# A change to a kernel

A Trainium2 kernel in raw Bass. Each change is traced through the code before it is run; then its result is given, and at the end why.

## The inputs

From the reference program:

~~~python
D_MODEL = 2048
BATCH = 1
SEQ = 512
DEPTH = 1
HEAD_DIM = 128
MIX_WIDTH = D_MODEL
N_RET_HEADS = MIX_WIDTH // HEAD_DIM // 2
N_DIFF_HEADS = MIX_WIDTH // HEAD_DIM // 2
RET_DK = HEAD_DIM
RET_DV = HEAD_DIM
RET_WIDTH = N_RET_HEADS * RET_DV
DIFF_DQK = HEAD_DIM // 2
DIFF_DV = HEAD_DIM
DIFF_WIDTH = N_DIFF_HEADS * DIFF_DV
D_FF = 4 * D_MODEL
RET_CHUNK = 128
Q_BLOCK = 128
ROPE_THETA = 500000.0
RET_THETA = 10000.0
DIFF_ROT_DIM = DIFF_DQK // 4
NORM_EPS = 1e-6
GN_EPS = 1e-5
IN_SPLITS = (RET_WIDTH, RET_WIDTH, RET_WIDTH, RET_WIDTH,
             N_DIFF_HEADS * 2 * DIFF_DQK, N_DIFF_HEADS * 2 * DIFF_DQK, DIFF_WIDTH)
IN_WIDTH = sum(IN_SPLITS)
kernel_name = "hybrid_retention_diffattn_block"
_drawn_inputs = setup_inputs
def setup_inputs(seed: int = 0) -> dict:
    key = jax.random.key(seed)
    ks = jax.random.split(key, 18)
    f32 = jnp.float32
    x = jax.random.normal(ks[0], (BATCH, SEQ, D_MODEL), f32)
    c = jax.random.normal(ks[1], (BATCH, D_MODEL), f32)
    w_ada = jax.random.normal(ks[2], (DEPTH, D_MODEL, 6 * D_MODEL), f32) * (0.5 * D_MODEL ** -0.5)
    b_ada = jax.random.normal(ks[3], (DEPTH, 6 * D_MODEL), f32) * 0.02
    norm1_w = 1.0 + 0.05 * jax.random.normal(ks[4], (DEPTH, D_MODEL), f32)
    norm2_w = 1.0 + 0.05 * jax.random.normal(ks[5], (DEPTH, D_MODEL), f32)
    w_in = jax.random.normal(ks[6], (DEPTH, D_MODEL, IN_WIDTH), f32) * D_MODEL ** -0.5
    ret_gn_w = 1.0 + 0.05 * jax.random.normal(ks[7], (DEPTH, RET_WIDTH), f32)
    diff_lq1 = 0.1 * jax.random.normal(ks[8], (DEPTH, DIFF_DQK), f32)
    diff_lk1 = 0.1 * jax.random.normal(ks[9], (DEPTH, DIFF_DQK), f32)
    diff_lq2 = 0.1 * jax.random.normal(ks[10], (DEPTH, DIFF_DQK), f32)
    diff_lk2 = 0.1 * jax.random.normal(ks[11], (DEPTH, DIFF_DQK), f32)
    diff_subln_w = 1.0 + 0.05 * jax.random.normal(ks[12], (DEPTH, DIFF_WIDTH), f32)
    w_out = jax.random.normal(ks[13], (DEPTH, MIX_WIDTH, D_MODEL), f32) * MIX_WIDTH ** -0.5
    w_mlp1 = jax.random.normal(ks[14], (DEPTH, D_MODEL, D_FF), f32) * D_MODEL ** -0.5
    w_mlp2 = jax.random.normal(ks[15], (DEPTH, D_FF, D_MODEL), f32) * D_FF ** -0.5
    final_norm_w = 1.0 + 0.05 * jax.random.normal(ks[16], (D_MODEL,), f32)
    return {"x": x, "c": c, "w_ada": w_ada, "b_ada": b_ada, "norm1_w": norm1_w,
            "norm2_w": norm2_w, "w_in": w_in, "ret_gn_w": ret_gn_w,
            "diff_lq1": diff_lq1, "diff_lk1": diff_lk1, "diff_lq2": diff_lq2,
            "diff_lk2": diff_lk2, "diff_subln_w": diff_subln_w, "w_out": w_out,
            "w_mlp1": w_mlp1, "w_mlp2": w_mlp2, "final_norm_w": final_norm_w}
def setup_inputs(seed=0):
    import zlib
    import numpy as np
    out = dict(_drawn_inputs(seed))
    spreads = {}
    factors = {'norm1_w': 3.733,
     'ret_gn_w': 8.0,
     'diff_lq1': 5.977,
     'diff_lk1': 64.0,
     'diff_lq2': 64.0,
     'diff_subln_w': 32.2,
     'norm2_w': 8.0,
     'diff_lk2': 8.0}
    for name, (base, spread) in spreads.items():
        noise = np.random.default_rng([zlib.crc32(name.encode()), seed]).standard_normal(out[name].shape)
        drawn = base * np.exp(spread * noise) if base else spread * noise
        out[name] = __import__('jax').numpy.asarray(drawn.astype(out[name].dtype))
    for name, factor in factors.items():
        out[name] = (out[name] * factor).astype(out[name].dtype)
    return out
~~~

## The kernel

This version passes the check below. Parts that the changes do not touch are left out, as marked.

~~~python
from contextlib import ExitStack
import numpy as np
import concourse.bass as bass
from concourse import mybir
F32 = mybir.dt.float32
F32R = mybir.dt.float32r
BF16 = mybir.dt.bfloat16
ALU = mybir.AluOpType
ACT = mybir.ActivationFunctionType
AX_X = mybir.AxisListType.X
P128 = 128
D = 2048
TOK = 512
KT = D // P128
TB = TOK // P128
HD = 128
NRET = 8
NDIF = 8
DQK = HD // 2
FF = 4 * D
HALF = D // 2
NORM_EPS = 1e-6
GN_EPS = 1e-5
LAM_INIT = 0.8 - 0.6
QK_SCALE = float(DQK) ** -0.5
# ... lines 26 to 29 left out
BLOCKS = 8
CHUNK = BLOCKS * P128
NRAW = 4
NW = 2
NADA = 4
NADA_1 = 6
MLP_GROUPS = FF // P128 // BLOCKS
EARLY = 4
FIRST = KT
C_DIF = FIRST + 6 * EARLY + 8 * (NRET - 1 - EARLY)
C_OUT = C_DIF + 6 * NDIF
C_MLP = C_OUT + 2 * KT
PER_GROUP = 4 * BLOCKS
# ... lines 43 to 48 stand in the diff
    return Count(A_RET + 2 * (COLS_6 * (h - 1) if h <= EARLY else C_LAST))
ADA_6 = (0, 1, 1, 2, 0, 1)
ADA_8 = (1,) * 8
ADA_LAST = (0, 1, 1, 2, 0, 0)
COLS_6, COLS_8, COLS_LAST = sum(ADA_6), sum(ADA_8), sum(ADA_LAST)
# ... lines 54 to 57 left out
K_GROUPS = ((0,),) + tuple((k, k + 1) for k in range(1, KT - 1, 2)) + ((KT - 1,),)
GROUP_OF = {k: g for g, ks in enumerate(K_GROUPS) for k in ks}
# ... lines 60 to 62 left out
STRIP = [0, 512, 896, 1152]
STRIPS = 1280
ROWS = [0, 128, 384, 768]
V_B1, V_B, V_N1, V_N2, V_FIN, V_HEAD = 0, 32, 96, 112, 128, 144
N_VEC = 160
class Count:
    def __init__(self, base, *terms):
        self.base, self.terms = base, terms
    def __add__(self, n):
        return Count(self.base + n, *self.terms)
    def value(self, per=1, add=0):
        total = self.base // per + add
        for factor, register in self.terms:
            assert factor % per == 0
            total = (factor // per) * register + total
        return total
    def place(self, ring):
        assert all(factor % ring == 0 for factor, _ in self.terms)
        return self.base % ring
    def above(self, n):
        return bool(self.terms) or self.base >= n
# ... lines 84 to 99 left out
def block_kernel(nc, x_t, c, ada, weights, vecs, lams, rot, decay, ident_in, mask_in, out):
    with ExitStack() as ctx:
        def sb(name, shape, dt=F32):
            return ctx.enter_context(nc.sbuf_tensor(name, shape, dt))
        def sem(name):
            return ctx.enter_context(nc.semaphore(name))
        raw = sb("raw", [P128, NRAW, CHUNK])
        w_hi = sb("w_hi", [P128, NW, CHUNK], F32R)
        w_lo = sb("w_lo", [P128, NW, CHUNK], F32R)
        act_hi = sb("act_hi", [P128, KT, TOK], F32R)
        act_lo_at = ExitStack()
        act_lo = act_lo_at.enter_context(nc.sbuf_tensor("act_lo", [P128, KT, TOK], F32R))
        act_lo_at.close()
        rows_out = sb("rows_out", [P128, TB, D])
        xy = sb("xy", [P128, KT, TOK])
# ... lines 115 to 119 left out
        ident = ident_r[:].bitcast(F32)
        ln_shift = sb("ln_shift", [P128, 1])
        minus_half = sb("minus_half", [P128, TB])
        mod1 = sb("mod1", [P128, KT, 2])
        modr = sb("modr", [P128, 4, KT])
        amul = sb("amul", [P128, 2, KT])
# ... lines 126 to 129 left out
        tok_v = sb("tok_v", [P128, TB])
        tok_r = sb("tok_r", [P128, TB])
# ... lines 132 to 143 left out
        sq, sq_head, ve = in_turn([("sq", pair, F32)], [("sq_head", row, F32), ("ve", row, F32)])
        hf, o_sb, sq_hi = in_turn([("hf", pair, F32)], [("o_sb", row, F32), ("sq_hi", row, F32R)])
        _, v_lo, rot_a, rot_b = in_turn([("rot_0", row, F32), ("v_lo", row, F32R)],
                                        [("rot_a", row, F32), ("rot_b", row, F32)])
        ssq, rs0 = in_turn([("ssq", row, F32)], [("rs0", row, F32)])
        r_all, rs1 = in_turn([("r_all", row, F32)], [("rs1", row, F32)])
        sq_lo = sb("sq_lo", row, F32R)
        ssq, rs0, r_all, rs1 = ssq[:], rs0[:], r_all[:], rs1[:]
# ... lines 152 to 156 left out
        def sbh(name, shape, dt=F32):
            return heads.enter_context(nc.sbuf_tensor(name, shape, dt))
# ... lines 159 to 188 left out
        u_hi = sb("u_hi", [P128, BLOCKS, TOK], F32R)
        u_lo = sb("u_lo", [P128, BLOCKS, TOK], F32R)
        relu = sb("relu", [P128, 2, TOK])
        usq = sb("usq", [P128, 2, TOK])
        bank = [ctx.enter_context(nc.psum_tensor(f"bank{i}", [P128, TOK], F32)) for i in range(8)]
        ps_a, ps_b, ps_c, ps_d = bank[4:8]
# ... lines 195 to 199 left out
        x_landed = [sem(f"x_landed{i}") for i in range(KT // 2)]
        hi_ready, lo_ready, chunk_done = sem("hi_ready"), sem("lo_ready"), sem("chunk_done")
        const_ready, setup_ready = sem("const_ready"), sem("setup_ready")
        silu_ready, dot_done = sem("silu_ready"), sem("dot_done")
        mod_summed, mod_ready, scale_ready = sem("mod_summed"), sem("mod_ready"), sem("scale_ready")
        modr_summed, modr_ready = sem("modr_summed"), sem("modr_ready")
        lam_dotted, lam_exped, lam_ready = sem("lam_dotted"), sem("lam_exped"), sem("lam_ready")
        sq_ready, ssq_ready = sem("sq_ready"), sem("ssq_ready")
        mean_done, tok_v_ready, tok_r_ready = sem("mean_done"), sem("tok_v_ready"), sem("tok_r_ready")
        spread_done, r_all_ready = sem("spread_done"), sem("r_all_ready")
        hf_ready, h_ready = sem("hf_ready"), sem("h_ready")
        act_hi_ready, act_ready = sem("act_hi_ready"), sem("act_ready")
        q_read, k_read, q_ready, k_ready = sem("q_read"), sem("k_read"), sem("q_ready"), sem("k_ready")
        v_ready, gate_ready, y_ret_ready = sem("v_ready"), sem("gate_ready"), sem("y_ret_ready")
        v_summed, v_mean_ready = sem("v_summed"), sem("v_mean_ready")
        scores_done, scores2_done, strips_ready = sem("scores_done"), sem("scores2_done"), sem("strips_ready")
        v_turned, v_tok_ready = sem("v_turned"), sem("v_tok_ready")
        o_done, o_ready = sem("o_done"), sem("o_ready")
        sq_head_ready, var_done, ve_ready = sem("sq_head_ready"), sem("var_done"), sem("ve_ready")
        ln_ready, rs0_ready, rs_ready = sem("ln_ready"), sem("rs0_ready"), sem("rs_ready")
        newton, half_ready, turned = sem("newton"), sem("half_ready"), sem("turned")
        rotated_hi, rotated = sem("rotated_hi"), sem("rotated")
        wide_read = sem("wide_read")
        v_hi_ready, sq_lo_ready = sem("v_hi_ready"), sem("sq_lo_ready")
        y_part_ready, y_dif_ready, root_gated = sem("y_part_ready"), sem("y_dif_ready"), sem("root_gated")
        top_ready, ntop_ready, prob_ready = sem("top_ready"), sem("ntop_ready"), sem("prob_ready")
        top2_ready, ntop2_ready, prob2_ready = sem("top2_ready"), sem("ntop2_ready"), sem("prob2_ready")
        rtotal_ready, r_first_ready = sem("rtotal_ready"), sem("r_first_ready")
# ... lines 228 to 233 stand in the diff
        block = ctx.enter_context(nc.Block())
        @block.sync
        def _(sp):
            def load_raw(s):
                r = s.place(NRAW)
                before = s + -NRAW
                if not s.terms and before.base in WHOLE:
                    sp.wait_ge(chunk_done, before.base + 1)
# ... lines 242 to 244 left out
            def load_ada(a):
                r = ada_place(a)[0]
                ring = NADA if a.above(A_RET) else NADA_1
                if a.above(ring):
                    sp.wait_ge(dot_done, a.value(1, 1 - ring))
                sp.dma_start(ada_at(r), ada[a.value()]).then_inc(ada_landed[r], 16)
            def load_phase(h, s0, slots):
                part = 0
# ... lines 253 to 281 left out
            for s in range(C_OUT, C_MLP):
                if C_OUT + 4 <= s < C_OUT + 12:
                    p = s - C_OUT - 4
                    sp.wait_ge(act_ready, KT + 2 * p + 2)
                    sp.dma_start(xy[:, 2 * p:2 * p + 2], x_t[:, 2 * p:2 * p + 2]).then_inc(x_landed[p], 16)
                load_raw(Count(s))
                m = (s - C_OUT - 4) // 2
                if s % 2 == C_OUT % 2 and 4 <= m < 12:
                    for a in range(4):
                        load_ada(Count(A_RET + 2 * C_GATE2 + 4 * (m - 4) + a))
            with sp.Fori(0, (N_CHUNKS - C_MLP) // 4) as i:
                for j in range(4):
                    load_raw(Count(C_MLP + j, (4, i)))
            for tb in range(TB):
                if tb < 3:
                    sp.wait_ge(scaled_v, tb + 1)
                else:
                    sp.wait_ge(scaled_s, 1)
                sp.dma_start(out[tb * P128:(tb + 1) * P128, :], rows_out[:, tb]).then_inc(out_written, 16)
# ... lines 301 to 325 stand in the diff
                pe.wait_ge(h_ready, WHOLE.index(k) + 1)
                for i in range(BLOCKS):
                    mm = pe.matmul(bank[i][:], raw[:, k % NRAW, i * P128:(i + 1) * P128], xy[:, k],
# ... lines 329 to 349 stand in the diff
                return pe.matmul(acc, stationary[1], moving[0], start=False, stop=stop)
            def exact_turn(acc, hi, lo):
                pe.matmul(acc, hi, ident_r[:], start=True, stop=False)
                return pe.matmul(acc, lo, ident_r[:], start=False, stop=True)
            def ret_scores(hp):
                pe.wait_ge(q_ready, hp + 1)
                pe.wait_ge(k_ready, hp + 1)
                for jb, (acc, at) in enumerate([(ps_a, 0), (ps_b, 0), (ps_c, 0), (ps_c, 256)]):
                    n = TOK - jb * P128
                    keys = slice(jb * P128, (jb + 1) * P128)
                    mm = exact_product(acc[:, at:at + n], (k_hi[:, keys], k_lo[:, keys]),
                                       (q_hi[:, jb * P128:], q_lo[:, jb * P128:]))
                mm.then_inc(scores_done, 1)
            def dif_scores(hp, blocks, done):
                for ib, banks, at in blocks:
                    n = (ib + 1) * P128
                    queries = slice(ib * P128, (ib + 1) * P128)
                    for i, (q, k) in enumerate(((q_hi, k_hi), (q_hi, k_lo), (q_lo, k_hi))):
                        for comp, acc in enumerate(banks):
                            rows = slice(comp * DQK, (comp + 1) * DQK)
                            mm = pe.matmul(acc[:, at:at + n], q[rows, queries], k[rows, 0:n], start=i == 0, stop=i == 2)
                mm.then_inc(done, 1)
# ... lines 372 to 379 left out
            def turn_v(hp):
                pe.wait_ge(v_ready, hp + 1)
                for tb in range(TB):
                    tokens = slice(tb * P128, (tb + 1) * P128)
                    mm = exact_turn(ps_d[:, tokens], v_hi[:, tokens], v_lo[:, tokens])
                mm.then_inc(v_turned, 1)
            def turn_diff(hp):
                pe.wait_ge(diff_ready, hp - NRET + 1)
                for jb, (acc, at) in enumerate([(ps_a, 0), (ps_b, 0), (ps_c, 0), (ps_c, 256)]):
                    for ib in range(jb, TB):
                        to = at + (ib - jb) * P128
                        mm = pe.transpose(acc[:, to:to + P128],
                                          prob[:, 0, ROWS[ib] + jb * P128:ROWS[ib] + (jb + 1) * P128], ident)
                mm.then_inc(diff_turned, 1)
            def head_out(hp):
                pe.wait_ge(strips_ready, hp + 1)
                pe.wait_ge(v_tok_ready, hp + 1)
                for jb in range(TB):
                    mm = pe.matmul(ps_a[:, jb * P128:], v_tok[:, jb], strips[:, STRIP[jb]:STRIP[jb] + TOK - jb * P128],
                                   start=(jb == 0), stop=(jb == TB - 1), skip_group_check=True)
                mm.then_inc(o_done, 1)
# ... lines 401 to 409 left out
            def project(h, s0, slots, stage):
                for j in range(slots):
                    late = j == 0 and stage is ret_stage
# ... lines 413 to 415 left out
                        pe.wait_ge((q_read, k_read, v_ready, gate_ready)[j // 2], h)
                    tile_chunk(s0 + j, j // 2, j % 2)
                    if late:
                        if isinstance(h, int) and h == 1:
# ... lines 420 to 426 stand in the diff
                    whole_chunk(k)
                else:
                    first_chunk(k)
            pe.wait_ge(setup_ready, 2)
            pe.wait_ge(act_ready, KT)
            for h in range(1, EARLY + 1):
                project(h, Count(FIRST + 6 * (h - 1)), 6, ret_stage)
            with pe.Fori(EARLY + 1, NRET) as h:
# ... lines 435 to 437 left out
            with pe.Fori(0, 3) as i:
                for e in range(2):
                    project(2 * i + (NRET + 2 + e), Count(C_DIF + 12 + 6 * e, (12, i)), 6, dif_stage)
            for j in range(8):
                if j in dif_stage:
                    dif_stage[j](NRET + NDIF - 1)
                if j == 0:
# ... lines 445 to 456 stand in the diff
                for half in range(2):
# ... lines 458 to 464 stand in the diff
                    for t in range(4):
                        up_tile(g, t, q, Count(s0.base + 2 * t, *s0.terms, (8, q)))
            def down_group(g, s0):
                with pe.Fori(0, 4) as q:
                    for t in range(4):
# ... lines 470 to 476 stand in the diff
            down_group(0, Count(C_MLP + 16))
            with pe.Fori(1, MLP_GROUPS - 1) as g:
                up_group(g, Count(C_MLP, (PER_GROUP, g)))
                down_group(g, Count(C_MLP + 16, (PER_GROUP, g)))
            g = MLP_GROUPS - 1
            s0 = Count(C_MLP + PER_GROUP * g)
            up_group(g, s0)
            def turn_tile(m):
# ... lines 485 to 487 left out
                for tb in range(TB):
                    mm = pe.transpose(bank[4 + m % 2][:, tb * P128:(tb + 1) * P128],
                                      hf[:, m % 2, tb * P128:(tb + 1) * P128], ident)
                mm.then_inc(z_turned, 1)
            for m in range(KT):
                down_tile(g, m % 4, m // 4, s0 + (16 + m), m == 0)
                if m >= 1:
# ... lines 495 to 501 stand in the diff
                r, w = s.place(NRAW), w_place(s)
                act.wait_ge(raw_landed[r], 16 * s.value(NRAW, 1))
                before = w_before(s)
                if before is not None:
                    act.wait_ge(chunk_done, before)
# ... lines 507 to 524 stand in the diff
                to = xy[:, NRET + h] if isinstance(h, int) else xy[:, bass.ds(h + NRET, 1)].squeeze(1)
                nc.scalar.activation(to, source[:], ACT.Silu).then_inc(gate_ready, 1)
            def take_v(h, s_end):
                act.wait_ge(chunk_done, s_end.value())
                nc.scalar.activation(v_hi[:], bank[2][:], ACT.Copy).then_inc(v_hi_ready, 1)
            def round_rotated(n, to):
                act.wait_ge(rotated, n)
                nc.scalar.activation(to[:], rot_a, ACT.Copy).then_inc(rotated_hi, 1)
            def take_v_tok(hp):
                act.wait_ge(v_turned, hp + 1)
                nc.scalar.activation(v_tok[:].rearrange("p a b -> p (a b)"), ps_d[:], ACT.Copy).then_inc(v_tok_ready, 1)
            def centre_v(hp):
                act.wait_ge(v_turned, hp + 1)
                act.wait_ge(v_mean_ready, hp + 1)
                for tb in range(TB):
                    op = nc.scalar.activation(v_tok[:, tb], ps_d[:, tb * P128:(tb + 1) * P128], ACT.Identity,
                                              bias=v_mean[:, tb:tb + 1])
                op.then_inc(v_tok_ready, 1)
            def take_o(hp):
                act.wait_ge(o_done, hp + 1)
                nc.scalar.activation(sq_hi, ps_a[:], ACT.Square, scale=0.5)
                nc.scalar.activation(sq_head, ps_a[:], ACT.Square, scale=0.5).then_inc(sq_head_ready, 1)
                if not isinstance(hp, int) or hp >= 1:
                    act.wait_ge(y_part_ready, hp)
                nc.scalar.activation(o_sb, ps_a[:], ACT.Copy).then_inc(o_ready, 1)
# ... lines 550 to 553 left out
            def second_term(hp):
                act.wait_ge(r_first_ready, hp - NRET + 1)
                for ib in range(TB):
                    cols = slice(ROWS[ib], ROWS[ib] + (ib + 1) * P128)
# ... lines 558 to 565 left out
            def softmax(hp, blocks, ready, done):
                act.wait_ge(ready, hp - NRET + 1)
                for ib, banks, at in blocks:
                    n = (ib + 1) * P128
                    for comp, acc in enumerate(banks):
                        u = 4 * comp + ib
                        e = nc.scalar.activation(prob[:, comp, ROWS[ib]:ROWS[ib] + n], acc[:, at:at + n], ACT.Exp,
                                                 bias=ntop[:, u:u + 1], scale=QK_SCALE, accum_out=total[:, u:u + 1])
# ... lines 574 to 636 left out
            def split_y(k):
# ... lines 638 to 641 left out
                nc.scalar.activation(act_hi[:, k], xy[:, k], ACT.Copy).then_inc(act_hi_ready, 1)
# ... lines 643 to 645 left out
            for j in range(8):
                if j < 7:
                    round_w(Count(C_OUT + j + 1))
                    if j == 6:
                        round_w(Count(C_OUT + 8))
                    for k in Y_SPLITS[j]:
                        split_y(k)
                if j in dif_stage:
                    dif_stage[j](NRET + NDIF - 1)
            round_w(Count(C_OUT + 9))
            for m in range(4):
                square_x(KT + m, (bank_free[m % 4], m // 4 + 1))
# ... lines 658 to 670 stand in the diff
                round_w(Count(C_MLP + j + 1))
            def take_u(g, i, t, s_end):
                n = 8 * g + i
                act.wait_ge(chunk_done, s_end.value())
                if not isinstance(n, int) or n >= 2:
                    act.wait_ge(u_ready, n - 1)
                nc.scalar.activation(relu[:, t % 2], bank[t][:], ACT.Relu).then_inc(relu_ready, 1)
                act.wait_ge(relu_ready, n + 1)
                nc.scalar.activation(u_hi[:, i], relu[:, t % 2], ACT.Square).then_inc(u_hi_ready, 1)
            def up_quad(g, q, s0):
                for t in range(4):
                    for half in range(2):
                        round_w(s0 + (2 * t + half + 1))
# ... lines 684 to 692 left out
            with act.Fori(1, MLP_GROUPS - 1) as g:
                with act.Fori(0, 2) as q:
                    up_quad(g, q, Count(C_MLP, (PER_GROUP, g), (8, q)))
                down_group(Count(C_MLP + 16, (PER_GROUP, g)))
            g = MLP_GROUPS - 1
            s0 = C_MLP + PER_GROUP * g
            with act.Fori(0, 2) as q:
                up_quad(g, q, Count(s0, (8, q)))
            for m in range(KT):
                if m < KT - 1:
                    round_w(Count(s0 + 17 + m))
                square_x(2 * KT + m, (bank_free[m % 4], 4 + 4 * g + m // 4 + 1))
                if m >= 2:
# ... lines 706 to 712 stand in the diff
        @block.vector
        def _(dve):
            def rest_w(s):
                r, w = s.place(NRAW), w_place(s)
                dve.wait_ge(hi_ready, made(s))
                nc.vector.tensor_tensor(w_lo[:, w], raw[:, r], w_hi[:, w].bitcast(F32), ALU.subtract).then_inc(lo_ready, 1)
            def dot_ada(a, to):
                r, landed = ada_place(a)
                dve.wait_ge(ada_landed[r], 16 * landed)
                half = a.base % 2
                nc.vector.tensor_tensor_reduce(ada_at(r), ada_at(r), silu_c[:, half * HALF:(half + 1) * HALF],
                                               1.0, 0.0, ALU.mult, ALU.add, to).then_inc(dot_done, 1)
            def dots1(k, e):
                dot_ada(Count(4 * k + e), part1[:, k, e // 2, e % 2:e % 2 + 1])
            def modulation1(g):
                ks = slice(K_GROUPS[g][0], K_GROUPS[g][-1] + 1)
                n = len(K_GROUPS[g])
                dve.wait_ge(dot_done, 4 * ks.stop)
                nc.vector.tensor_tensor(sum1[:, 0:n], part1[:, ks, :, 0], part1[:, ks, :, 1], ALU.add).then_inc(mod_summed, 1)
                dve.wait_ge(mod_summed, g + 1)
                bias = vec[:, V_B1 + 2 * ks.start:V_B1 + 2 * ks.stop].rearrange("p (a b) -> p a b", b=2)
                nc.vector.tensor_tensor(mod1[:, ks], sum1[:, 0:n], bias, ALU.add).then_inc(mod_ready, 1)
                dve.wait_ge(mod_ready, g + 1)
                nc.vector.scalar_tensor_tensor(amul[:, 0, ks], mod1[:, ks, 0], 1.0,
                                               vec[:, V_N1 + ks.start:V_N1 + ks.stop], ALU.add, ALU.mult)\
# ... lines 738 to 747 stand in the diff
                    dve.wait_ge(act_ready, 2 * KT + k - 1 if n else SPLIT.index(k - 2) + 1)
                nc.vector.scalar_tensor_tensor(hf[:, k % 2], xy[:, k], amul[:, n, k:k + 1], r_all, ALU.mult, ALU.mult)\
                    .then_inc(hf_ready, 1)
            def modulated_rest(n, k):
                shift = mod1[:, k, 1:2] if n == 0 else modr[:, 1, k:k + 1]
                dve.wait_ge(act_hi_ready, 2 * KT * n + k + 1)
                nc.vector.scalar_tensor_tensor(act_lo[:, k], hf[:, k % 2], shift, act_hi[:, k].bitcast(F32),
                                               ALU.add, ALU.subtract).then_inc(act_ready, 1)
            def whole_rest(k):
# ... lines 757 to 766 stand in the diff
            def rotate(h, src, s_end, read, is_k, dif):
                n = 2 * h + is_k
                dve.wait_ge(chunk_done, s_end.value())
                if is_k:
                    dve.wait_ge(q_ready, h + 1)
# ... lines 772 to 777 left out
                nc.vector.tensor_tensor(rot_a, src[:], cos, ALU.mult)
                if dif:
# ... lines 780 to 782 left out
                    nc.vector.tensor_tensor(rot_b, rot_b, sin, ALU.mult).then_inc(turned, 1)
                    dve.wait_ge(turned, n - 2 * NRET + 1)
                else:
                    nc.vector.tensor_tensor(rot_b[0:64], src[64:128], sin[64:128], ALU.mult)
                    nc.vector.tensor_tensor(rot_b[64:128], src[0:64], sin[0:64], ALU.mult).then_inc(read, 1)
                    dve.wait_ge(read, h + 1)
                nc.vector.tensor_tensor(rot_a, rot_a, rot_b, ALU.add).then_inc(rotated, 1)
# ... lines 790 to 833 left out
            def row_tops(hp, blocks, scores, found, ready):
# ... lines 835 to 844 left out
                first = blocks[-1][0]
                cols = [t[:].rearrange("p (a b) -> p a b", a=2)[:, :, first:first + 2] for t in (ntop, top)]
# ... lines 847 to 858 left out
            def combine(hp):
                dve.wait_ge(second_ready, hp - NRET + 1)
                for ib in range(TB):
                    cols = slice(ROWS[ib], ROWS[ib] + (ib + 1) * P128)
# ... lines 863 to 873 left out
            def modulation_sum(n, col, width, dots):
# ... lines 875 to 880 left out
                bias = vec[:, bass.ds(col + V_B, width)] if not isinstance(col, int) else vec[:, V_B + col:V_B + col + width]
                nc.vector.tensor_tensor(to, sumr[:, 0:width], bias, ALU.add).then_inc(modr_ready, 1)
            def head_ret(h, s0, slots, dif=False):
                part = 0
# ... lines 885 to 903 left out
                first, end = ada_phase(h), ada_phase(h) + 2 * sum(slots)
# ... lines 905 to 1024 left out
            def residual(part, m, t, s_end):
                dve.wait_ge(chunk_done, s_end.value())
                if isinstance(m, int):
                    to, gate_col = xy[:, m], modr[:, part, m:m + 1]
                else:
                    to, gate_col = xy[:, bass.ds(m, 1)].squeeze(1), modr[:, part, bass.ds(m, 1)]
                nc.vector.scalar_tensor_tensor(to, bank[t][:], gate_col, to, ALU.mult, ALU.add).then_inc(bank_free[t], 1)
            def residual_out(m, s_end):
                dve.wait_ge(x_landed[m // 2], 32)
                residual(0, m, m % 4, s_end)
            for m in range(4):
                residual_out(m, Count(C_OUT + 8))
                if m == 0:
                    rest_w(Count(C_OUT + 9))
# ... lines 1039 to 1047 stand in the diff
                        n = m // 4 - 2
                        modulation_sum(NRET + 1 + n, C_GATE2 + 8 * n, 8, A_RET + 2 * C_GATE2 + 16 * (n + 1))
                    if m < 12:
# ... lines 1051 to 1062 stand in the diff
                    for k in range(2 * j + 2, 2 * j + 4):
                        modulated_rest(1, k)
                rest_w(Count(C_MLP + j + 1))
            def rest_u(g, i, t):
                n = 8 * g + i
                dve.wait_ge(relu_ready, n + 1)
                nc.vector.tensor_tensor(usq[:, t % 2], relu[:, t % 2], relu[:, t % 2], ALU.mult).then_inc(usq_ready, 1)
                dve.wait_ge(usq_ready, n + 1)
                dve.wait_ge(u_hi_ready, n + 1)
                nc.vector.tensor_tensor(u_lo[:, i], usq[:, t % 2], u_hi[:, i].bitcast(F32), ALU.subtract).then_inc(u_ready, 1)
            def up_quad(g, q, s0):
                for t in range(4):
                    for half in range(2):
                        rest_w(s0 + (2 * t + half + 1))
                    rest_u(g, 4 * q + t, t)
            def down_group(s0):
                with dve.Fori(0, 4) as q:
                    for t in range(4):
                        done = Count(s0.base + t + 1, *s0.terms, (4, q))
# ... lines 1082 to 1093 left out
            s0 = C_MLP + PER_GROUP * g
            with dve.Fori(0, 2) as q:
                up_quad(g, q, Count(s0, (8, q)))
            def take_tile(m):
                dve.wait_ge(z_turned, m + 1)
                nc.vector.tensor_copy(rows_out[:, :, m * P128:(m + 1) * P128],
                                      bank[4 + m % 2][:].rearrange("p (a b) -> p a b", a=TB)).then_inc(tile_ready, 1)
            for m in range(KT):
                if m < KT - 1:
                    rest_w(Count(s0 + 17 + m))
                residual(3, m, m % 4, Count(s0 + 17 + m))
                if m >= 1:
# ... lines 1106 to 1113 stand in the diff
                nc.vector.tensor_scalar(tile, tile, tok_r[:, tb:tb + 1], None, ALU.mult).then_inc(scaled_v, 1)
        @block.gpsimd
# ... lines 1116 to 1122 stand in the diff
            def rest_q(h):
                rest_rotated(2 * h + 1, q_hi, q_lo, q_ready)
            def rest_k(h):
                rest_rotated(2 * h + 2, k_hi, k_lo, k_ready)
            def square_rest(hp):
                pool.wait_ge(sq_head_ready, hp + 1)
                nc.gpsimd.tensor_tensor(sq_lo, sq_head, sq_hi.bitcast(F32), ALU.subtract).then_inc(sq_lo_ready, 1)
            def refine_root(hp):
                pool.wait_ge(rs0_ready, hp + 1)
                nc.gpsimd.tensor_tensor(rs1, ve, rs0, ALU.mult).then_inc(newton, 1)
                pool.wait_ge(newton, 3 * hp + 1)
                nc.gpsimd.tensor_tensor(rs1, rs1, rs0, ALU.mult).then_inc(newton, 1)
                pool.wait_ge(newton, 3 * hp + 2)
                nc.gpsimd.tensor_scalar(rs1, rs1, -0.5, 1.5, ALU.mult, ALU.add).then_inc(newton, 1)
                pool.wait_ge(newton, 3 * hp + 3)
                nc.gpsimd.tensor_tensor(rs1, rs1, rs0, ALU.mult).then_inc(rs_ready, 1)
            nc.gpsimd.memset(ln_shift[:], 0.5 * float(np.log(LN_SCALE))).then_inc(half_ready, 1)
            nc.gpsimd.memset(minus_half[:], -0.5).then_inc(half_ready, 1)
# ... lines 1141 to 1150 left out
                rest_q(h)
                square_rest(h - 1)
                rest_k(h)
                refine_root(h - 1)
            square_rest(NRET + NDIF - 1)
# ... lines 1156 to 1161 stand in the diff
def tile_chunks(blocks, ms):
    n_k = blocks.shape[0]
    b = blocks[:, ms].reshape(n_k // BLOCKS, BLOCKS, len(ms), P128, P128)
    return b.transpose(2, 0, 3, 1, 4).reshape(-1, P128, CHUNK)
def first_chunks(blocks, ms):
# ... lines 1167 to 1170 left out
def weight_chunks(w_in, w_out, w1, w2):
    b_in, b_out, b_up, b_down = (blocks_of(w) for w in (w_in, w_out, w1, w2))
    first = [0, NRET, 2 * NRET] + [3 * NRET + h for h in range(EARLY + 1)]
# ... lines 1174 to 1182 left out
def ada_rows(w_ada):
    cols = w_ada.T.reshape(6, KT, P128, 2, HALF).transpose(0, 1, 3, 2, 4)
    first = np.stack([cols[1], cols[0]], axis=1).reshape(-1, P128, HALF)
# ... lines 1186 to 1241 left out
~~~

## The check

Each version is built for the chip and then run in the instruction-level simulator with its race detector on. The run must end, and the outputs must be finite and agree with the reference within bounds. A version can fail by a data race, a semaphore race, a deadlock, NaN or inf, wrong values, a read of memory that it has not written, or a refusal by the build. The simulator fills memory that was never written with NaN and refuses most reads of bytes that still belong to an earlier tile.

## Change 1, to the kernel above

~~~diff
--- before.py
+++ after.py
@@ -43,6 +43,16 @@
 N_CHUNKS = C_MLP + PER_GROUP * MLP_GROUPS
 A_RET = 4 * KT
 N_ADA = 12 * KT
+NORM_BLOCKS = ((0, 1, 2, 3), (0, 1), (2, 3), (0, 1, 2, 3))
+NORM_SQUARES = (KT, 2 * KT, 2 * KT + 1, 3 * KT + 1)
+def norm_tokens(n):
+    return slice(NORM_BLOCKS[n - 1][0] * P128, (NORM_BLOCKS[n - 1][-1] + 1) * P128)
+def norm_columns(n):
+    return slice(NORM_BLOCKS[n - 1][0], NORM_BLOCKS[n - 1][-1] + 1)
+def half_tokens(part):
+    return slice(part * TOK // 2, (part + 1) * TOK // 2)
+def squares(m):
+    return m + (1 if m >= 2 * KT else 0)
 def ada_phase(h):
     if not isinstance(h, int):
         return Count(A_RET + 2 * (C_LOOP - COLS_8 * (EARLY + 1)), (2 * COLS_8, h))
@@ -228,6 +238,8 @@
         second_ready, diff_ready, diff_turned = sem("second_ready"), sem("diff_ready"), sem("diff_turned")
         bank_free = [sem(f"bank_free{i}") for i in range(4)]
         relu_ready, u_hi_ready, usq_ready, u_ready = sem("relu_ready"), sem("u_hi_ready"), sem("usq_ready"), sem("u_ready")
+        tile_half_done, x_half_ready = sem("tile_half_done"), sem("x_half_ready")
+        hf_half_ready, act_hi_half_ready, act_half_ready = sem("hf_half_ready"), sem("act_hi_half_ready"), sem("act_half_ready")
         z_ready, z_turned, tile_ready = sem("z_ready"), sem("z_turned"), sem("tile_ready")
         scaled_v, scaled_s = sem("scaled_v"), sem("scaled_s")
         out_written = sem("out_written")
@@ -301,25 +313,26 @@
             sp.wait_ge(out_written, 16 * TB)
         @block.tensor
         def _(pe):
-            def split_products(pairs, s):
+            def split_products(pairs, s, done=chunk_done):
                 w = w_place(s)
                 pe.wait_ge(hi_ready, made(s))
                 for i, acc, hi, lo, first, _, ready in pairs:
                     if ready is not None:
                         pe.wait_ge(*ready)
                     stationary = w_hi[:, w, i * P128:(i + 1) * P128]
-                    pe.matmul(acc[:], stationary, hi, start=first, stop=False)
-                    pe.matmul(acc[:], stationary, lo, start=False, stop=False)
+                    pe.matmul(acc, stationary, hi, start=first, stop=False)
+                    pe.matmul(acc, stationary, lo, start=False, stop=False)
                 pe.wait_ge(lo_ready, made(s))
                 for i, acc, hi, _, _, last, _ in pairs:
-                    mm = pe.matmul(acc[:], w_lo[:, w, i * P128:(i + 1) * P128], hi, start=False, stop=last)
-                mm.then_inc(chunk_done, 1)
+                    mm = pe.matmul(acc, w_lo[:, w, i * P128:(i + 1) * P128], hi, start=False, stop=last)
+                if done is not None:
+                    mm.then_inc(done, 1)
             def tile_chunk(s, b, half):
-                split_products([(i, bank[b], act_hi[:, 8 * half + i], act_lo[:, 8 * half + i],
+                split_products([(i, bank[b][:], act_hi[:, 8 * half + i], act_lo[:, 8 * half + i],
                                  half == 0 and i == 0, half == 1 and i == BLOCKS - 1, None)
                                 for i in range(BLOCKS)], s)
             def first_chunk(k):
-                split_products([(i, bank[i], act_hi[:, k], act_lo[:, k], k == 0, k == KT - 1,
+                split_products([(i, bank[i][:], act_hi[:, k], act_lo[:, k], k == 0, k == KT - 1,
                                  (act_ready, SPLIT.index(k) + 1) if i == 0 else None) for i in range(BLOCKS)], Count(k))
             def whole_chunk(k):
                 pe.wait_ge(raw_landed[k % NRAW], 16 * (k // NRAW + 1))
@@ -329,21 +342,32 @@
                                    start=k == 0, stop=k == KT - 1)
                 mm.then_inc(chunk_done, 1)
             def quad_chunk(s, j, ready0):
-                split_products([(i, bank[i % 4], act_hi[:, 2 * j + i // 4], act_lo[:, 2 * j + i // 4],
+                split_products([(i, bank[i % 4][:], act_hi[:, 2 * j + i // 4], act_lo[:, 2 * j + i // 4],
                                  j == 0 and i < 4, j == 7 and i >= 4,
                                  (act_ready, ready0 + 2 * j + i // 4 + 1) if i % 4 == 0 else None)
                                 for i in range(BLOCKS)], s)
-            def token_scale(n):
-                pe.wait_ge(ssq_ready, [KT, 2 * KT, 3 * KT][n - 1])
-                for tb in range(TB):
+            def tile_part(s, b, half, part, done):
+                cols = half_tokens(part)
+                split_products([(i, bank[b][:, cols], act_hi[:, 8 * half + i, cols], act_lo[:, 8 * half + i, cols],
+                                 half == 0 and i == 0, half == 1 and i == BLOCKS - 1, None)
+                                for i in range(BLOCKS)], s, done)
+            def quad_part(s, j, part, ready, done):
+                cols = half_tokens(part)
+                split_products([(i, bank[i % 4][:, cols], act_hi[:, 2 * j + i // 4, cols], act_lo[:, 2 * j + i // 4, cols],
+                                 j == 0 and i < 4, j == 7 and i >= 4,
+                                 (ready[0], ready[1] + 2 * j + i // 4 + 1) if i % 4 == 0 else None)
+                                for i in range(BLOCKS)], s, done)
+            def token_sums(n):
+                pe.wait_ge(ssq_ready, NORM_SQUARES[n - 1])
+                for tb in NORM_BLOCKS[n - 1]:
                     mm = pe.matmul(ps_a[:, tb:tb + 1], ssq[:, tb * P128:(tb + 1) * P128], inv_d[:], start=True, stop=True)
                 mm.then_inc(mean_done, 1)
-                if n < 3:
-                    pe.wait_ge(tok_r_ready, n)
-                    for tb in range(TB):
-                        mm = pe.matmul(ps_b[:, tb * P128:(tb + 1) * P128], tok_r[:, tb:tb + 1].broadcast_to([P128, P128]),
-                                       ident, start=True, stop=True)
-                    mm.then_inc(spread_done, 1)
+            def token_spread(n):
+                pe.wait_ge(tok_r_ready, n)
+                for tb in NORM_BLOCKS[n - 1]:
+                    mm = pe.matmul(ps_b[:, tb * P128:(tb + 1) * P128], tok_r[:, tb:tb + 1].broadcast_to([P128, P128]),
+                                   ident, start=True, stop=True)
+                mm.then_inc(spread_done, 1)
             def exact_product(acc, stationary, moving, start=True, stop=True):
                 pe.matmul(acc, stationary[0], moving[0], start=start, stop=False)
                 pe.matmul(acc, stationary[0], moving[1], start=False, stop=False)
@@ -420,7 +444,8 @@
                             pe.wait_ge(gate_ready, 1 + EARLY)
                         stage[j](h - 1)
             pe.wait_ge(const_ready, 4)
-            token_scale(1)
+            token_sums(1)
+            token_spread(1)
             pe.wait_ge(r_all_ready, 1)
             for k in range(KT):
                 if k in WHOLE:
@@ -445,12 +470,24 @@
                     for s, n in ((q_read, 16), (k_read, 16), (v_ready, 16), (gate_ready, NRET)):
                         pe.wait_ge(s, n)
                 quad_chunk(Count(C_OUT + j), j, KT)
-            with pe.Fori(1, 4) as g:
+            with pe.Fori(1, 3) as g:
                 for t in range(4):
                     pe.wait_ge(bank_free[t], g)
                     for half in range(2):
                         tile_chunk(Count(C_OUT + 2 * t + half, (8, g)), t, half)
-            token_scale(2)
+            for t in range(3):
+                pe.wait_ge(bank_free[t], 3)
+                for half in range(2):
+                    tile_chunk(Count(C_OUT + 24 + 2 * t + half), t, half)
+            pe.wait_ge(bank_free[3], 3)
+            last = C_MLP - 2
+            tile_part(Count(last), 3, 0, 0, None)
+            tile_part(Count(last + 1), 3, 1, 0, tile_half_done)
+            tile_part(Count(last), 3, 0, 1, chunk_done)
+            token_sums(2)
+            tile_part(Count(last + 1), 3, 1, 1, chunk_done)
+            token_spread(2)
+            token_sums(3)
             def up_tile(g, t, q, s):
                 pe.wait_ge(bank_free[t], 4 * g + 4)
                 pe.wait_ge(relu_ready, 8 * g + 4 * q + t - 3)
@@ -458,7 +495,7 @@
                     tile_chunk(s + half, t, half)
             def down_tile(g, t, q, s, first_wait):
                 pe.wait_ge(bank_free[t], 4 * g + 4 + q)
-                split_products([(i, bank[t], u_hi[:, i], u_lo[:, i], i == 0, i == BLOCKS - 1,
+                split_products([(i, bank[t][:], u_hi[:, i], u_lo[:, i], i == 0, i == BLOCKS - 1,
                                  (u_ready, 8 * g + i + 1) if first_wait else None) for i in range(BLOCKS)], s)
             def up_group(g, s0):
                 with pe.Fori(0, 2) as q:
@@ -470,7 +507,12 @@
                         down_tile(g, t, q, Count(s0.base + t, *s0.terms, (4, q)), t == 0)
             for t in range(4):
                 pe.wait_ge(bank_free[t], 4)
-            for j in range(8):
+            quad_part(Count(C_MLP), 0, 0, (act_half_ready, 0), None)
+            token_spread(3)
+            quad_part(Count(C_MLP + 1), 1, 0, (act_half_ready, 0), None)
+            for j in range(2):
+                quad_part(Count(C_MLP + j), j, 1, (act_ready, 2 * KT), chunk_done)
+            for j in range(2, 8):
                 quad_chunk(Count(C_MLP + j), j, 2 * KT)
             for t in range(4):
                 up_tile(0, t, 1, Count(C_MLP + 8 + 2 * t))
@@ -495,7 +537,7 @@
                     turn_tile(m - 1)
             turn_tile(KT - 1)
             pe.wait_ge(tile_ready, KT - 1)
-            token_scale(3)
+            token_sums(4)
         @block.scalar
         def _(act):
             def round_w(s):
@@ -507,18 +549,30 @@
                 nc.scalar.activation(w_hi[:, w], raw[:, r], ACT.Copy).then_inc(hi_ready, 1)
             def spread(n):
                 act.wait_ge(spread_done, n)
-                nc.scalar.activation(r_all, ps_b[:], ACT.Copy).then_inc(r_all_ready, 1)
+                cols = norm_tokens(n)
+                nc.scalar.activation(r_all[:, cols], ps_b[:, cols], ACT.Copy).then_inc(r_all_ready, 1)
             def modulated_hi(n, k):
                 act.wait_ge(hf_ready, KT * n + k + 1)
                 shift = mod1[:, k, 1:2] if n == 0 else modr[:, 1, k:k + 1]
                 if n == 0 and k in WHOLE:
                     nc.scalar.activation(xy[:, k], hf[:, k % 2], ACT.Identity, bias=shift).then_inc(h_ready, 1)
                 nc.scalar.activation(act_hi[:, k], hf[:, k % 2], ACT.Identity, bias=shift).then_inc(act_hi_ready, 1)
+            def modulated_hi_part(k, part):
+                cols = half_tokens(part)
+                act.wait_ge(*((hf_half_ready, k + 1) if part == 0 else (hf_ready, KT + k + 1)))
+                nc.scalar.activation(act_hi[:, k, cols], hf[:, k % 2, cols], ACT.Identity, bias=modr[:, 1, k:k + 1])\
+                    .then_inc(act_hi_half_ready if part == 0 else act_hi_ready, 1)
+            def square_part(part):
+                m = 2 * KT - 1
+                cols = half_tokens(part)
+                act.wait_ge(*((x_half_ready, 1) if part == 0 else (bank_free[3], 4)))
+                act.wait_ge(ssq_ready, m - 1)
+                nc.scalar.activation(sq[:, m % 2, cols], xy[:, KT - 1, cols], ACT.Square).then_inc(sq_ready, 1)
             def square_x(m, x_wait):
                 act.wait_ge(*x_wait)
                 ring = 4 if m < KT else 2
                 if m % KT >= ring:
-                    act.wait_ge(ssq_ready, m - ring + 1)
+                    act.wait_ge(ssq_ready, squares(m) - ring + 1)
                 nc.scalar.activation(square_at(m), xy[:, m % KT], ACT.Square).then_inc(sq_ready, 1)
             def take_gate(h, source, s_end):
                 act.wait_ge(chunk_done, s_end.value())
@@ -658,13 +712,23 @@
             for g in range(1, 4):
                 for t in range(4):
                     for half in range(2 if (g, t) != (1, 0) else 1):
+                        if (g, t, half) == (3, 3, 1):
+                            square_part(0)
                         round_w(Count(C_OUT + 8 * g + 2 * t + half + (1 if (g, t) != (1, 0) else 2)))
                     m = 4 * g + t
-                    square_x(KT + m, (bank_free[m % 4], m // 4 + 1))
+                    if m < KT - 1:
+                        square_x(KT + m, (bank_free[m % 4], m // 4 + 1))
+            square_part(1)
             spread(2)
-            modulated_hi(1, 0)
-            modulated_hi(1, 1)
-            for j in range(8):
+            modulated_hi_part(0, 0)
+            modulated_hi_part(1, 0)
+            round_w(Count(C_MLP + 1))
+            modulated_hi_part(2, 0)
+            modulated_hi_part(3, 0)
+            spread(3)
+            for k in range(4):
+                modulated_hi_part(k, 1)
+            for j in range(1, 8):
                 if j < 7:
                     modulated_hi(1, 2 * j + 2)
                     modulated_hi(1, 2 * j + 3)
@@ -706,7 +770,7 @@
                     act.wait_ge(z_turned, m - 1)
                 nc.scalar.activation(hf[:, m % 2], xy[:, m], ACT.Copy,
                                      scale=vec[:, V_FIN + m:V_FIN + m + 1]).then_inc(z_ready, 1)
-            act.wait_ge(tok_r_ready, 3)
+            act.wait_ge(tok_r_ready, 4)
             act.wait_ge(tile_ready, KT)
             last = rows_out[:, 3]
             nc.scalar.activation(last, last, ACT.Copy, scale=tok_r[:, 3:4]).then_inc(scaled_s, 1)
@@ -738,10 +802,11 @@
                     .then_inc(scale_ready, 1)
             def token_mean(n):
                 dve.wait_ge(mean_done, n)
-                nc.vector.tensor_scalar(tok_v[:], ps_a[:, 0:TB], NORM_EPS, None, ALU.add).then_inc(tok_v_ready, 1)
+                cols = norm_columns(n)
+                nc.vector.tensor_scalar(tok_v[:, cols], ps_a[:, cols], NORM_EPS, None, ALU.add).then_inc(tok_v_ready, 1)
             def normed(n, k):
                 dve.wait_ge(scale_ready, GROUP_OF[k] + 1 if n == 0 else len(K_GROUPS) + 1)
-                dve.wait_ge(r_all_ready, n + 1)
+                dve.wait_ge(r_all_ready, 3 if n else 1)
                 if k >= 2 and n == 0 and k in WHOLE:
                     dve.wait_ge(act_hi_ready, k - 1)
                 elif k >= 2:
@@ -757,10 +822,34 @@
                 dve.wait_ge(h_ready, WHOLE.index(k) + 1)
                 dve.wait_ge(act_hi_ready, k + 1)
                 nc.vector.tensor_tensor(act_lo[:, k], xy[:, k], act_hi[:, k].bitcast(F32), ALU.subtract).then_inc(act_ready, 1)
+            def normed_part(k, part):
+                cols = half_tokens(part)
+                dve.wait_ge(scale_ready, len(K_GROUPS) + 1)
+                dve.wait_ge(r_all_ready, 2 + part)
+                if k >= 2:
+                    dve.wait_ge(*((act_half_ready, k - 1) if part == 0 else (act_ready, 2 * KT + k - 1)))
+                nc.vector.scalar_tensor_tensor(hf[:, k % 2, cols], xy[:, k, cols], amul[:, 1, k:k + 1], r_all[:, cols],
+                                               ALU.mult, ALU.mult).then_inc(hf_half_ready if part == 0 else hf_ready, 1)
+            def modulated_rest_part(k, part):
+                cols = half_tokens(part)
+                dve.wait_ge(*((act_hi_half_ready, k + 1) if part == 0 else (act_hi_ready, 2 * KT + k + 1)))
+                nc.vector.scalar_tensor_tensor(act_lo[:, k, cols], hf[:, k % 2, cols], modr[:, 1, k:k + 1],
+                                               act_hi[:, k, cols].bitcast(F32), ALU.add, ALU.subtract)\
+                    .then_inc(act_half_ready if part == 0 else act_ready, 1)
+            def residual_part(part):
+                m, cols = KT - 1, half_tokens(part)
+                dve.wait_ge(*((tile_half_done, 1) if part == 0 else (chunk_done, C_MLP)))
+                nc.vector.scalar_tensor_tensor(xy[:, m, cols], bank[3][:, cols], modr[:, 0, m:m + 1], xy[:, m, cols],
+                                               ALU.mult, ALU.add).then_inc(x_half_ready if part == 0 else bank_free[3], 1)
+            def sum_square_part(part):
+                m, cols = 2 * KT - 1, half_tokens(part)
+                dve.wait_ge(sq_ready, m + 1 + part)
+                dve.wait_ge(ssq_ready, m)
+                nc.vector.tensor_tensor(ssq[:, cols], ssq[:, cols], sq[:, m % 2, cols], ALU.add).then_inc(ssq_ready, 1)
             def sum_square(m):
-                dve.wait_ge(sq_ready, m + 1)
+                dve.wait_ge(sq_ready, squares(m) + 1)
                 if m % KT:
-                    dve.wait_ge(ssq_ready, m)
+                    dve.wait_ge(ssq_ready, squares(m))
                     nc.vector.tensor_tensor(ssq, ssq, square_at(m), ALU.add).then_inc(ssq_ready, 1)
                 else:
                     nc.vector.tensor_copy(ssq, square_at(m)).then_inc(ssq_ready, 1)
@@ -1039,9 +1128,11 @@
                 sum_square(KT + m)
             for g in range(1, 4):
                 for t in range(4):
+                    m = 4 * g + t
+                    if m == KT - 1:
+                        break
                     for half in range(2 if (g, t) != (1, 0) else 1):
                         rest_w(Count(C_OUT + 8 * g + 2 * t + half + (1 if (g, t) != (1, 0) else 2)))
-                    m = 4 * g + t
                     residual_out(m, Count(C_OUT + 2 * m + 2))
                     sum_square(KT + m)
                     if m in (8, 12):
@@ -1051,12 +1142,30 @@
                         for e in range(2):
                             col = 2 * (m - 4) + e
                             modulation_rest(Count(A_RET + 2 * (C_GATE2 + col)), col % 8)
+            rest_w(Count(C_MLP - 1))
+            dve.wait_ge(x_landed[KT // 2 - 1], 32)
+            residual_part(0)
+            sum_square_part(0)
             token_mean(2)
-            for k in range(2):
-                normed(1, k)
-            for k in range(2):
-                modulated_rest(1, k)
-            for j in range(8):
+            rest_w(Count(C_MLP))
+            residual_part(1)
+            sum_square_part(1)
+            normed_part(0, 0)
+            normed_part(1, 0)
+            token_mean(3)
+            modulated_rest_part(0, 0)
+            modulated_rest_part(1, 0)
+            normed_part(2, 0)
+            normed_part(3, 0)
+            modulated_rest_part(2, 0)
+            modulated_rest_part(3, 0)
+            rest_w(Count(C_MLP + 1))
+            for k in range(0, 4, 2):
+                normed_part(k, 1)
+                normed_part(k + 1, 1)
+                modulated_rest_part(k, 1)
+                modulated_rest_part(k + 1, 1)
+            for j in range(1, 8):
                 if j < 7:
                     for k in range(2 * j + 2, 2 * j + 4):
                         normed(1, k)
@@ -1106,8 +1215,8 @@
                     take_tile(m - 1)
                 sum_square(2 * KT + m)
             take_tile(KT - 1)
-            token_mean(3)
-            dve.wait_ge(tok_r_ready, 3)
+            token_mean(4)
+            dve.wait_ge(tok_r_ready, 4)
             dve.wait_ge(tile_ready, KT)
             for tb in range(3):
                 tile = rows_out[:, tb]
@@ -1116,7 +1225,8 @@
         def _(pool):
             def token_root(n):
                 pool.wait_ge(tok_v_ready, n)
-                nc.gpsimd.tensor_tensor(tok_r[:], tok_v[:], minus_half[:], ALU.pow).then_inc(tok_r_ready, 1)
+                cols = norm_columns(n)
+                nc.gpsimd.tensor_tensor(tok_r[:, cols], tok_v[:, cols], minus_half[:, cols], ALU.pow).then_inc(tok_r_ready, 1)
             def rest_rotated(n, to_hi, to_lo, ready):
                 pool.wait_ge(rotated_hi, n)
                 nc.gpsimd.tensor_tensor(to_lo[:], rot_a, to_hi[:].bitcast(F32), ALU.subtract).then_inc(ready, 1)
@@ -1156,6 +1266,7 @@
             refine_root(NRET + NDIF - 1)
             token_root(2)
             token_root(3)
+            token_root(4)
 def blocks_of(w):
     k, m = w.shape
     return w.reshape(k // P128, P128, m // P128, P128).transpose(0, 2, 1, 3)
~~~

### Trace

1. The hunks, in order.
- Constants: `NORM_BLOCKS`, `NORM_SQUARES` = (16, 32, 33, 49), and the slice helpers.
- Semaphores: `tile_half_done`, `x_half_ready` and three `*_half_*` ones.
- PE helpers: `split_products` takes APs and `done`. `tile_part` and `quad_part` are added. `token_scale` becomes `token_sums` (ps_a) and `token_spread` (ps_b).
- PE output projection: tile m=15 (bank 3) runs in two token halves, and norm 2 splits into norms 2 and 3.
- PE MLP start: chunks C_MLP and C_MLP+1 run in halves over banks 0-3, then `quad_chunk` for j=2..7.
- ACT: partial `spread`, `modulated_hi_part`, `square_part`, new index `squares(m)`.
- DVE: partial `token_mean`, `normed_part`, `modulated_rest_part`, `residual_part`, `sum_square_part`.
- Pool: column slices, and `token_root(4)`.

2. Do the square counts hold? Before m=31, `sq_ready` and `ssq_ready` reach 31. Part 0 makes `sq_ready` 32. `sum_square_part(0)` waits for 31+1+0=32 and for `ssq_ready` 31, and then makes that 32. `token_sums(2)` waits for 32. Part 1 goes to 33, and `token_sums(3)` waits for 33. Norm 4 has `squares(47)`=48, so `ssq_ready` ends at 49. `NORM_SQUARES` matches. The sum of the first square of the last norm, m=32, waits for `sq_ready` 34, the 34th square. The indices agree.

3. Do the chunk counts hold? The loop g=1..2 gives 16 chunks, t=0..2 gives 6, and the last tile gives 2 through its part-1 calls. With the first 8 that is 32, so `chunk_done` reaches C_MLP. `last` stays in its w slot until its part-1 call increments `chunk_done`. At (3,3,1) ACT runs `square_part(0)` and then `round_w(C_MLP)`, whose slot belonged to `last`. In `tile_part` the slots of both `last` and `last+1` are live, and NW=2 holds both.

4. Is there a cycle around the last tile? PE finishes part 0 after `rest_w(C_MLP-1)`, which DVE issues first. DVE then needs only `tile_half_done` and x. ACT squares after `x_half_ready`. PE's `tile_part(last,3,0,1)` needs `hi_ready` and `lo_ready` values already reached. `token_sums(2)` needs ssq=32, which needs DVE and ACT only. `rest_w(C_MLP)` needs ACT's round, which needs `chunk_done` from the `last` part-1 call, and that call precedes `token_sums(2)`. No cycle is found.

5. What does bank 3 see during that overlap? PE runs
`tile_part(Count(last + 1), 3, 1, 0, tile_half_done)` and directly after it
`tile_part(Count(last), 3, 0, 1, chunk_done)`, 24 matmuls of 256 columns into bank 3, columns 256:512. DVE runs `residual_part(0)`: `dve.wait_ge(tile_half_done, 1)`, then reads `bank[3][:, 0:256]`. Both touch all four quadrants of one 2 KiB bank (512 fp32). The columns differ, but the Trainium skill's PSUM page states that two engines on one bank × quadrant at once collide even at disjoint columns, with error 1004 and mostly wrong reads.

6. Does any line order the two? The part-1 call waits on `hi_ready` and `lo_ready`. `made(s)` is left out, but these counts were already needed by the part-0 calls on the same chunks, so they add nothing. Its tuples carry `ready` None. The first PE wait that follows from the DVE read is `ssq_ready` 32 in `token_sums(2)`, issued after the `last` part-1 matmuls. In the other direction DVE waits for the part-0 increment only, not for `chunk_done`. So a DVE read and PE writes of bank 3 are unordered on every schedule. This is a bank conflict.

7. Does the second start in bank 3 damage data? Part 0 is complete when `tile_part(last,3,0,1)` sets start. That clears bits and not data, and nothing accumulates onto columns 0:256 later. The values stay whole.

8. Are ps_a and ps_b guarded? `token_mean(2)` reads ps_a columns 0:2. `token_sums(3)` waits for ssq 33, and DVE issues `residual_part(1)` and `sum_square_part(1)` after that read; the square between them comes through ACT. DVE's own `tok_v_ready` increment for the mean leads to Pool's `tok_r_ready` 2, and `token_spread(2)` waits for it before `token_sums(3)` on PE. The edge closes it. `token_spread(3)` writes ps_b 256:512 after `quad_part(C_MLP,0,0)`, which needs `act_half_ready` 1; that follows `normed_part`, which waits for `r_all_ready` 2, incremented by ACT's read. Ordered.

9. Do the MLP halves accumulate properly? `quad_part(C_MLP, 0, 0)` starts banks 0-3 on columns 0:256, and `quad_part(C_MLP+1, 1, 0)` adds j=1. These groups have not stopped. Then `quad_part` with j=0, part 1 issues start=True on columns 256:512 of each bank. The Trainium skill's PSUM page says `first_mm` clears the written bits of the whole 2 KiB bank. Columns 0:256 now hold j=0,1 sums with their bits clear.

10. What follows on those columns? Part 1 of j=1 touches only 256:512. Then `quad_chunk(Count(C_MLP + 2), 2, 2 * KT)` has start `j == 0 and i < 4` = False over 512 columns. In columns 0:256 its first matmul per bank overwrites, so the contributions of act rows k=0..3 are lost for 256 tokens in four up-projection tiles. Later matmuls add onto that. If no group check objects first, the result is finite and wrong on every schedule. `head_out` passes `skip_group_check=True` while these matmuls do not, so a group check could also object; its exact rule is not printed.

11. Do the waits of the MLP start close? ACT: parts 0 and 1 of half 0, `round_w(C_MLP+1)`, parts 2 and 3, `spread(3)`. DVE: `normed_part(2,0)` waits for `act_half_ready` 1, from `modulated_rest_part(0,0)` issued earlier. `token_mean(3)` precedes those rests, so `tok_r_ready` 3 arrives and PE reaches `token_spread(3)` after `act_half_ready` 2. `hf_ready` counts 17..20 over half 1, and `normed(1,4)` then waits for `act_ready` 35. The counts fit, with no hang.

12. Are the new operands legal? The Pool slices of tok_r, tok_v and minus_half lie in SBUF. The halves are unit-step fp32 or float32r. `r_all[:, 0:256]` is written before part-0 readers wait for `r_all_ready` 2, and whole-row readers wait for 3.

13. Ranking: the bank 3 conflict of steps 5 and 6 comes in the output projection, before the MLP, and is unordered on every schedule. The lost partial sums of steps 9 and 10 come later. A race detector that knows banks should stop at bank 3; one that compares bytes alone would pass it and leave the fault of steps 9 and 10. The forecast is the bank conflict first, with wrong values as the close alternative.

Verdict before the run: it fails with a data race (chance of passing: 3 in 100).

### Result

The version failed with a data race.

~~~text
PsumBankConflict: PSUM bank conflict (core 0): DVE READ(bank3) and the earlier PE WRITE(bank3) both use PSUM bank 3, partitions 0-31, and nothing orders them: the earlier instruction is PE instruction #3947 and engine DVE is only synchronized with PE instructions through #3928.
Prior Instruction I-3850 :  PE Matmult out=[dt.float32@bank3_set+256:[[512, 128], [1, 256]]] in=[dt.float32r@act_hi_set+1280:[[8192, 128], [1, 256]], dt.float32r@w_lo_set+256:[[2048, 128], [1, 128]]] start_tensor_calc=False stop_tensor_calc=False tile_size=(128, 128) tile_position=(0, 0) 
Current Instruction I-8819 : DVE TensorScalarPtr wait:S[tile_half_done]>=1 out=[dt.float32@xy_set+7680:[[8192, 128], [1, 256]]] in=[dt.float32@bank3_set:[[512, 128], [1, 256]], dt.float32@modr_set+15:[[64, 128], [1, 1]], dt.float32@xy_set+7680:[[8192, 128], [1, 256]]] op0=AluOpType.mult reverse0=False op1=AluOpType.add reverse1=False apply_transpose=False is_tensor_scalar_addr=False is_scalar_tensor_tensor=True is_tensor_tensor_scan=False negate_second_output=False  update:S[x_half_ready]++1
~~~

## Trying a fix

Steps 5 and 6: PE instruction #3947 (I-3850) is a part-1 `tile_part` write at bank3+256, I-8819 is `residual_part(0)`, and #3928 is its `tile_half_done` edge. Part 1 needs another bank. Steps 9 and 10 need one full-bank start for `quad_part`.

~~~diff
--- before.py
+++ after.py
@@ -355,5 +355,5 @@
                 cols = half_tokens(part)
                 split_products([(i, bank[i % 4][:, cols], act_hi[:, 2 * j + i // 4, cols], act_lo[:, 2 * j + i // 4, cols],
-                                 j == 0 and i < 4, j == 7 and i >= 4,
+                                 False, j == 7 and i >= 4,
                                  (ready[0], ready[1] + 2 * j + i // 4 + 1) if i % 4 == 0 else None)
                                 for i in range(BLOCKS)], s, done)
@@ -484,7 +484,8 @@
             tile_part(Count(last), 3, 0, 0, None)
             tile_part(Count(last + 1), 3, 1, 0, tile_half_done)
-            tile_part(Count(last), 3, 0, 1, chunk_done)
+            pe.wait_ge(bank_free[0], 4)
+            tile_part(Count(last), 0, 0, 1, chunk_done)
             token_sums(2)
-            tile_part(Count(last + 1), 3, 1, 1, chunk_done)
+            tile_part(Count(last + 1), 0, 1, 1, chunk_done)
             token_spread(2)
             token_sums(3)
@@ -508,4 +509,6 @@
             for t in range(4):
                 pe.wait_ge(bank_free[t], 4)
+                pe.matmul(bank[t][:], ident[0:DQK, DQK:DQK + 1].broadcast_to([DQK, P128]), ssq[0:DQK, :],
+                          start=True, stop=False)
             quad_part(Count(C_MLP), 0, 0, (act_half_ready, 0), None)
             token_spread(3)
@@ -840,5 +843,5 @@
                 m, cols = KT - 1, half_tokens(part)
                 dve.wait_ge(*((tile_half_done, 1) if part == 0 else (chunk_done, C_MLP)))
-                nc.vector.scalar_tensor_tensor(xy[:, m, cols], bank[3][:, cols], modr[:, 0, m:m + 1], xy[:, m, cols],
+                nc.vector.scalar_tensor_tensor(xy[:, m, cols], bank[3 * (1 - part)][:, cols], modr[:, 0, m:m + 1], xy[:, m, cols],
                                                ALU.mult, ALU.add).then_inc(x_half_ready if part == 0 else bank_free[3], 1)
             def sum_square_part(part):
~~~

Part 1 moves to bank 0, free after tile 12's residual, so bank 3 has no PE writer during the DVE read. A zero product, an off-diagonal column of `ident` against finite `ssq`, starts all 512 columns once; both halves then accumulate. The waits add no cycle and the counts stay. The main risks are the group check on partial columns, the 64-row broadcast operand and a left-out reader. Chance of passing: 72 in 100.

The patched version passed the check.

The run confirms that the patched version passes the check, though it was not run on a chip. The move to bank 0 cures the bank conflict and keeps the overlap; the start hunk was not run alone. `residual_part(1)` now reads bank 0 but still increments `bank_free[3]`; the zero product into bank 0 comes after that read because `token_sums(3)` waits for `ssq_ready` 33. "Part 1 needs another bank" is too strong: a wait for `x_half_ready` 1 before the part-1 matmuls would also order the pair, though it would give up their overlap with the read. "need one full-bank start" is too strong too: by the written-bits rule, a start on part 0 alone would also serve, as part 1 would overwrite cleared bits. The zero product costs four extra matmuls.

## Why change 1 failed

The deciding rule is the Trainium skill's on PSUM: two engines on one bank × 32-partition quadrant at once collide, even at disjoint columns.

Before the change, `residual` waited for the tile's last chunk, and the next writer of the bank waited for `bank_free`.

A chip can meet this fault too: where such accesses overlap, the run ends with status 1004 and the reads are mostly wrong.

The trace in hindsight. Steps 5 and 6 decided it, and the message confirms that pair. Step 6 touched the left-out `made`; the message settles both directions. It puts the PE write before the DVE read, so no PE wait held the write back for that read, and `through #3928` shows that DVE waited for no later PE instruction. Step 10's group-check remark and step 13's remark on a detector comparing bytes were not tested by the run.

The second fault of steps 9 and 10 (a part-1 start clearing the bits of columns 0:256) follows from the zero-region rule; its effect here was not run. The patched version does not have it: each bank is started once over all 512 columns with a zero product, and `quad_part` starts nothing. The check accepted half-width matmuls that accumulate inside that full-width start.

To carry over. When a tile in one PSUM bank is split into column halves so that another engine can read the first early, check that the second half's matmuls go to another bank or wait for that read, and that no second start flag clears the bits of a half still accumulating.
